# A change to a kernel

A Trainium2 kernel in raw Bass. Each change is traced through the code before it is run; then its result is given, and at the end why.

## The inputs

From the reference program:

~~~python
D_MODEL = 1024
BATCH = 1
SEQ = 512
DEPTH = 2
DEC_BATCH = 1
DEC_SEQ = 256
PAST_LEN = 128
N_MIXERS = 2
N_A = (DEPTH + 1) // 2
N_B = DEPTH // 2
CHUNK = 64
EPS = 1e-6
MLSTM_HEADS = 4
MLSTM_QK = D_MODEL // 2
MLSTM_V = D_MODEL
MLSTM_DK = MLSTM_QK // MLSTM_HEADS
MLSTM_DV = MLSTM_V // MLSTM_HEADS
MLSTM_IN = 2 * MLSTM_QK + 2 * MLSTM_V + 4 * MLSTM_HEADS
M_INIT = -1e30
GLA_HEADS = 4
GLA_K = D_MODEL // 2
GLA_V = D_MODEL
GLA_DK = GLA_K // GLA_HEADS
GLA_DV = GLA_V // GLA_HEADS
GLA_RANK = 16
GLA_TAU = 16.0
GLA_IN = 2 * GLA_K + 2 * GLA_V + 2 * GLA_RANK
D_FF = ((8 * D_MODEL // 3 + 255) // 256) * 256
kernel_name = "bidir_mlstm_gla_hybrid_encoder"
_drawn_inputs = setup_inputs
def setup_inputs(seed: int = 0) -> dict:
    key = jax.random.key(seed)
    ks = jax.random.split(key, 20)
    f32 = jnp.float32
    nrm = lambda k, s, sc: jax.random.normal(k, s, f32) * sc
    gate_offset = jnp.repeat(jnp.array([0.0, 3.0, 0.0, 3.0], f32), MLSTM_HEADS)
    return {
        "x_prompt": nrm(ks[0], (BATCH, SEQ, D_MODEL), 1.0),
        "x_sample": nrm(ks[1], (DEC_BATCH, DEC_SEQ, D_MODEL), 1.0),
        "norm_mix_g": 1.0 + nrm(ks[2], (DEPTH, D_MODEL), 0.02),
        "norm_ffn_g": 1.0 + nrm(ks[3], (DEPTH, D_MODEL), 0.02),
        "norm_final_g": 1.0 + nrm(ks[4], (D_MODEL,), 0.02),
        "mlstm_w_in": nrm(ks[5], (N_A, D_MODEL, MLSTM_IN), D_MODEL ** -0.5),
        "mlstm_b_gate": gate_offset + nrm(ks[6], (N_A, 4 * MLSTM_HEADS), 0.1),
        "mlstm_head_g": 1.0 + nrm(ks[7], (N_A, MLSTM_V), 0.02),
        "mlstm_w_out": nrm(ks[8], (N_A, MLSTM_V, D_MODEL), MLSTM_V ** -0.5),
        "gla_w_in": nrm(ks[9], (N_B, D_MODEL, GLA_IN), D_MODEL ** -0.5),
        "gla_w_a2": nrm(ks[10], (N_B, 2, GLA_RANK, GLA_K), GLA_RANK ** -0.5),
        "gla_b_a": nrm(ks[11], (N_B, 2, GLA_K), 0.1),
        "gla_head_g": 1.0 + nrm(ks[12], (N_B, GLA_V), 0.02),
        "gla_w_out": nrm(ks[13], (N_B, GLA_V, D_MODEL), GLA_V ** -0.5),
        "ffn_w_gu": nrm(ks[14], (DEPTH, D_MODEL, 2 * D_FF), D_MODEL ** -0.5),
        "ffn_w_down": nrm(ks[15], (DEPTH, D_FF, D_MODEL), D_FF ** -0.5),
    }
def setup_inputs(seed=0):
    import zlib
    import numpy as np
    out = dict(_drawn_inputs(seed))
    spreads = {}
    factors = {'norm_ffn_g': 2.774,
     'norm_final_g': 2.872,
     'mlstm_head_g': 3.997,
     'gla_b_a': 2.954,
     'gla_head_g': 6.312}
    for name, (base, spread) in spreads.items():
        noise = np.random.default_rng([zlib.crc32(name.encode()), seed]).standard_normal(out[name].shape)
        drawn = base * np.exp(spread * noise) if base else spread * noise
        out[name] = __import__('jax').numpy.asarray(drawn.astype(out[name].dtype))
    for name, factor in factors.items():
        out[name] = (out[name] * factor).astype(out[name].dtype)
    return out
~~~

## The kernel

This version passes the check below. Parts that the changes do not touch are left out, as marked.

~~~python
from contextlib import ExitStack
import concourse.bass as bass
from concourse import mybir
F32 = mybir.dt.float32
F32R = mybir.dt.float32r
ALU = mybir.AluOpType
ACT = mybir.ActivationFunctionType
P = 128
SEQS = (512, 256)
T = sum(SEQS)
HT = T // 2
TT = T // P
D = 1024
KC = D // P
NH = 4
DK = 128
DV = 256
QK = NH * DK
DFF = 2816
W = 256
EPS = 1e-6
M_INIT = -1e30
GLA_TAU = 16.0
RANK = 16
PIVOT = P // 2 - 1
BLOCKS = (8, 8, 6)
PAIRS = 25
PQ, PK, PV_, PO, POUT = 0, 1, 2, 4, 6
PGU, PDN = (8, 14, 20), (12, 18, 23)
FFP = sum(BLOCKS) // 2
X_BANK = [(1, 2, 3, 4, 5, 6, 7, 1), (5, 6, 7, 2, 5, 6, 7, 2)]
NORM_S = (0, 32, 48, 80)
Y_S = (16, 64)
FIRST_T = (0, 0, 0, 0, 4, 4)
LAST_T = (3, 3, 3, 3, 5, 5)
OUTS = [(0, 0), (0, 1), (0, 2), (0, 3), (1, 3), (1, 2), (1, 1), (1, 0), (0, 4), (0, 5), (1, 5), (1, 4)]
TURN_AT, SCORES_AT = (4, 6), 7
OUT_BANKS = [b if b == 4 or h % 2 == 0 else 13 - b
             for h in range(NH) for b in (6, 7, 4, 6, 7, 4, 6, 7, 4, 6, 7, 6)]
PIECES = [[(0, j) for j in range(4)], [(1, j) for j in range(4)], [(0, 4), (0, 5), (1, 4), (1, 5)]]
UPD = ((0, 1, 2, 4), (3, 2, 1, 5))
TURN = (3, 2, 4, 7)
def span(d, j):
    if d == 0:
        return j * P, (LAST_T[j] + 1 - j) * P
    return FIRST_T[j] * P, (j + 1 - FIRST_T[j]) * P
def offsets():
    out, at = {}, [0, 0]
    for d in range(2):
        for j in range(TT):
            out[d, j] = at[d]
            at[d] += span(d, j)[1]
    assert at[0] == at[1]
    return out, at[0]
OFF, PW = offsets()
def build(nc, x_prompt, x_sample, norm_mix_g, norm_ffn_g, norm_final_g,
# ... lines 57 to 63 left out
    with ExitStack() as ctx:
        def sb(name, shape, dt=F32, to=ctx):
            return to.enter_context(nc.sbuf_tensor(name, shape, dt))
        def sem(name):
            return ctx.enter_context(nc.semaphore(name))
# ... lines 69 to 121 left out
        HR = 2 * T + TT * (DV + 1)
# ... lines 123 to 144 left out
        bank = [ctx.enter_context(nc.psum_tensor(f"bank{i}", [P, 512], F32)) for i in range(8)]
# ... lines 146 to 173 left out
        a_hi_done, a_ready = sem("a_hi_done"), sem("a_ready")
        st_ready, cm_ready, exp_done, mask_done, p_ready = (
            sem("st_ready"), sem("cm_ready"), sem("exp_done"), sem("mask_done"), sem("p_ready"))
        pv_ready, den_step, fin_done = sem("pv_ready"), sem("den_step"), sem("fin_done")
        hsq_done, hln_done, hrstd_done, hsn_done, tr_ready = (
# ... lines 179 to 195 left out
            def load_x(t):
                src = x_prompt[0, t * P:(t + 1) * P, :] if t < 4 else x_sample[0, (t - 4) * P:(t - 3) * P, :]
                sp.dma_start(xs[:, t, :], src).then_inc(x_loaded[t], 16)
# ... lines 199 to 206 left out
            def load_w(q, s, src, wait=True):
                if wait:
                    sp.wait_ge(w_lo_ready, 2 * q + s - 1)
                sp.dma_start(raw[s][:, 0:src.shape[1], :], src).then_inc(raw_loaded[s], 16)
# ... lines 211 to 225 left out
                with sp.Fori(0, 2) as i:
                    for s in range(2):
                        load_w(i + q0 + POUT, s, w_out[L][:, :, bass.ds(i * (2 * W) + s * W, W)])
                if L == 0:
                    sp.wait_ge(gw_lo, 2)
                    sp.dma_start(gate_raw[:, :, :], w_in[1][:, :, 3072:3104]).then_inc(gate_w_loaded, 16)
                for b, nb in enumerate(BLOCKS):
                    c0 = sum(BLOCKS[:b])
                    with sp.Fori(0, nb // 2) as i:
                        for s in range(2):
                            load_w(i + q0 + PGU[b], s, w_gu[L][:, :, bass.ds(i * W + (s * DFF + c0 * P), W)])
                    with sp.Fori(0, 2) as i:
                        for s in range(2):
                            load_w(i + q0 + PDN[b], s, w_dn[L][:, c0:c0 + nb, bass.ds(i * (2 * W) + s * W, W)])
                    if L == 0 and b == 0:
                        sp.wait_ge(a2_zero, 1)
                        for k in range(3):
                            for d in range(2):
                                p0 = 32 * k + RANK * d
                                sp.dma_start(w_a2_raw[p0:p0 + RANK, d, :], gla_w_a2[0, d]).then_inc(a2_loaded, 16)
            for t in range(TT):
                for hf in range(2):
                    sp.wait_ge(fin_copied[hf], t + 1)
                dst = y_prompt[0, t * P:(t + 1) * P, :] if t < 4 else y_sample[0, (t - 4) * P:(t - 3) * P, :]
                sp.dma_start(dst, y_tok[:, t, :]).then_inc(y_stored, 16)
            sp.wait_ge(y_stored, 16 * TT)
        @block.tensor
        def _(pe):
            def mm(out, lhsT, rhs, start, stop):
                return nc.tensor.matmul(out, lhsT, rhs, start=start, stop=stop)
            def side_by_side(groups, parts, half, kdim, before=None, k_from=0, k_end=True):
                r_hi, r_lo = parts
                lasts = []
                for k in range(k_from, kdim):
                    if before is not None:
                        before(k)
                    r0, r1 = r_hi(k)[:, halves[half]], r_lo(k)[:, halves[half]]
                    end = k == kdim - 1 and k_end
                    for out, wh, wl in groups:
                        mm(out, wh(k), r0, k == 0, False)
                        mm(out, wh(k), r1, False, False)
                        last = mm(out, wl(k), r0, False, end)
                        if end:
                            lasts.append(last)
                return lasts
            h_parts = (lambda k: h_hi[:, k, :]), (lambda k: h_lo[:, k, :])
            y_parts_ = (lambda k: y_hi[k]), (lambda k: y_lo[k])
            a_parts = (lambda k: a_hi[:, k, :]), (lambda k: a_lo[:, k, :])
            def tile_begin(q, s):
                pe.wait_ge(w_lo_ready, 2 * q + s + 1)
                pe.wait_ge(taken[s], 4 * q)
            def of_tile(s, g):
                cs = slice(g % 2 * P, (g % 2 + 1) * P)
                return bank[4 * s + g][:, 0:HT], lambda k: w_hi[s][:, k, cs], lambda k: w_lo[s][:, k, cs]
            def tile_group(s, g, parts, kdim, before=None):
                last, = side_by_side([of_tile(s, g)], parts, g // 2, kdim, before)
                last.then_inc(mm_done[s], 1)
            def tile_seq(q, s, parts, kdim, before=(None,) * 4, hook=None):
                hook = hook or {}
                tile_begin(q, s)
                for g in range(4):
                    tile_group(s, g, parts, kdim, before[g])
                    if g in hook:
                        hook[g]()
            def sum_squares(e, half):
                if e == 0:
                    pe.wait_ge(x_diag, 3 * (half + 1))
                else:
                    pe.wait_ge(sq_acc, 16 * e - 2 + 2 * half)
                mm(bank[3 * half][:, 0:HT], ones[:, :], sq_sum[:, half, :], True, True).then_inc(ss_done, 1)
            def parts_of(e, half):
                def before(k):
                    pe.wait_ge(lo_ready, NORM_S[e] + 8 * half + k + 1)
                return before
            pe.wait_ge(consts, 4)
            pe.wait_ge(vec_loaded, 16 * 8)
            nc.tensor.transpose(bank[7][:, 0:64], vec_rows[:, :], ident[0:64, 0:64]).then_inc(vec_t, 1)
            def x_chunks(half):
                for t in range(3):
                    pe.wait_ge(x_loaded[3 * half + t], 16)
                for c in range(KC):
                    j = 8 * half + c
                    if j == 6:
                        pe.wait_ge(vec_ready, 1)
                    if j == 7:
                        pe.wait_ge(x_taken, 1)
                    if half:
                        pe.wait_ge(x_taken, max(8, j - 3))
                    for t in range(3):
                        last = nc.tensor.transpose(bank[X_BANK[half][c]][:, t * P:(t + 1) * P],
                                                   xs[:, 3 * half + t, c * P:(c + 1) * P], ident[:, :])
                    last.then_inc(x_t, 1)
                    if j == 3:
                        sum_squares(0, 0)
            x_chunks(0)
            def mlstm(q0):
                q1 = q0 + POUT
                pe.wait_ge(taken[0], 4 * q1)
                pe.wait_ge(taken[1], 4 * q1)
                def scores(h, tiles):
                    if h and tiles[0] == 0:
                        pe.wait_ge(p_ready, 12 * (h - 1) + 8)
                        if h >= 2:
                            pe.wait_ge(ht_ready, Y_S[0] + 4 * (h - 1))
                    if h and tiles[0] == 4:
                        pe.wait_ge(fin_done, 12 * (h - 1) + 9)
                    for j in tiles:
                        first, last_t = FIRST_T[j] * P, (LAST_T[j] + 1) * P
                        out = bank[j][:, :] if j < 4 else bank[4][:, (j - 4) * 256:(j - 3) * 256]
                        mm(out, k_of[h][:, j * P:(j + 1) * P], q_of[h][:, first:last_t], True, True
                           ).then_inc(st_ready, 1)
                def maxima(h, piece):
                    n = 3 * h + piece
                    if n:
                        pe.wait_ge(exp_done, 4 * n)
                    for d, cs, at_c in ([(0, slice(0, 512), 0)], [(1, slice(0, 512), 0)],
                                        [(0, slice(512, T), 0), (1, slice(512, T), 256)])[piece]:
                        r = 32 * d + h
                        last = mm(bank[5][:, at_c:at_c + cs.stop - cs.start],
                                  sel[:, r:r + 1].to_broadcast([100, P]), rows_m[:, cs], True, True)
                    last.then_inc(cm_ready, 1)
                def output(h, i):
                    d, t = OUTS[i]
                    n = 12 * h + i
                    b = OUT_BANKS[n]
                    if b in OUT_BANKS[:n]:
                        before = max(m for m in range(n) if OUT_BANKS[m] == b)
                        pe.wait_ge(fin_done, before + 1)
                    pe.wait_ge(p_ready, 12 * h + (t + 1 if i < 4 else 8 if i < 8 else 12))
                    if b == 4:
                        pe.wait_ge(p_ready, 12 * (h + 1))
                    js = range(FIRST_T[t], t + 1) if d == 0 else range(t, LAST_T[t] + 1)
                    for j in js:
                        at_c = OFF[d, j] + t * P - span(d, j)[0]
                        last = mm(bank[b][:, 0:DV + 1], decay[:, h % 2, d, at_c:at_c + P],
                                  v_all[:, h, j, :], j == js[0], j == js[-1])
                    last.then_inc(pv_ready, 1)
                def turn(h, g, b):
                    half, cc = g // 2, g % 2
                    pe.wait_ge(hsn_done, TT * (h + 1))
                    for t in range(3):
                        last = nc.tensor.transpose(bank[b][:, t * P:(t + 1) * P],
                                                   hs_m[:, h % 2, 3 * half + t, cc * P:(cc + 1) * P], ident[:, :])
                    last.then_inc(tr_ready, 1)
                pe.wait_ge(v_ones, 1)
                scores(0, range(TT))
                for piece in range(3):
                    maxima(0, piece)
                for h in range(NH):
                    for i in range(12):
                        output(h, i)
                        if h + 1 < NH and i % 4 == 0:
                            maxima(h + 1, i // 4)
                        if h and i in TURN_AT:
                            pe.wait_ge(p_ready, 12 * h + 8)
                            for g in range(2):
                                turn(h - 1, 2 * TURN_AT.index(i) + g, 2 * TURN_AT.index(i) + g)
                        if h + 1 < NH and i == SCORES_AT:
                            scores(h + 1, range(4))
                    if h + 1 < NH:
                        scores(h + 1, (4, 5))
                pe.wait_ge(ht_ready, Y_S[0] + 4 * (NH - 1))
                return lambda g: turn(NH - 1, g, 4 + g)
            def logit(h, d, half, b):
                mm(bank[b][:, 0:HT], w_a2[:, d, h * DK:(h + 1) * DK], rows_g[:, halves[half]], True, True
                   ).then_inc(z_ready, 1)
            def gla(q0):
                q1 = q0 + POUT
                pe.wait_ge(taken[0], 4 * q1)
                pe.wait_ge(taken[1], 4 * q1)
                def gate_logits(h):
                    if h >= 2:
                        pe.wait_ge(state_step, 8 * (h - 1))
                        pe.wait_ge(a_taken, 3 * (h - 1))
                        pe.wait_ge(kt_taken, 2 * (h - 1))
                        if h >= 3:
                            pe.wait_ge(ht_ready, Y_S[1] + 4 * (h - 2))
                    for d in range(2):
                        for half in range(2):
                            logit(h, d, half, 3 * d + half)
                def chunk_scores(h, g):
                    if g < 2 and h >= 2:
                        pe.wait_ge(ht_ready, Y_S[1] + 4 * (h - 2) + 2)
                    if g == 0 and h:
                        pe.wait_ge(a_taken, 3 * h)
                    if g == 1:
                        pe.wait_ge(z_taken, 4 * min(h + 2, NH))
                    if g == 2:
                        pe.wait_ge(a_taken, 3 * h + 1)
                    for i in range(2):
                        for d in range(2):
                            ts = slice((2 * g + i) * P, (2 * g + i + 1) * P)
                            last = mm(bank[2 + g % 2][:, (2 * i + d) * P:(2 * i + d + 1) * P],
                                      ke[:, h % 2, d, ts], qe[:, h % 2, d, ts], True, True)
                    last.then_inc(a_mm, 1)
                def keys_by_token(h, d):
                    if d == 0:
                        pe.wait_ge(z_taken, 4 * min(h + 2, NH))
                        if h >= 2:
                            pe.wait_ge(ht_ready, Y_S[1] + 4 * (h - 2) + 3)
                    if d == 1 and h:
                        pe.wait_ge(hsn_done, TT * (NH + h))
                    for i, t in enumerate(UPD[d]):
                        last = nc.tensor.transpose(bank[4 + 3 * d][:, i * P:(i + 1) * P],
                                                   ke[:, h % 2, d, t * P:(t + 1) * P], ident[:, :])
                    last.then_inc(kt_ready, 1)
                def updates(h, d):
                    pe.wait_ge(kt_taken, 2 * h + d + 1)
                    if d == 0 and h:
                        pe.wait_ge(hsn_done, TT * (NH + h - 1) + 4)
                    if d == 1:
                        pe.wait_ge(z_taken, 4 * min(h + 2, NH))
                        pe.wait_ge(state_step, 8 * h)
                    for i, t in enumerate(UPD[d]):
                        last = mm(bank[5 - 5 * d + i // 2][:, (i % 2) * DV:(i % 2 + 1) * DV], k_tok[:, d, i, :],
                                  v_all[:, h, t, 0:DV], True, True)
                        if i % 2:
                            last.then_inc(u_ready, 1)
                def outputs(h, g):
                    n = 3 * h + g
                    pe.wait_ge(a_summed, n + 1)
                    if g == 0:
                        pe.wait_ge(state_step, 8 * (h + 1))
                    if g == 2 and h:
                        pe.wait_ge(ht_ready, Y_S[1] + 4 * h)
                    for i in range(2):
                        t = 2 * g + i
                        ts = slice(t * P, (t + 1) * P)
                        ops = [(a_sb[:, g, i, 0, :], v_all[:, h, t, 0:DV])]
                        if t != FIRST_T[t]:
                            ops.append((qe[:, h % 2, 0, ts], s_piv[:, 0, UPD[0].index(t - 1), :]))
                        if t != LAST_T[t]:
                            ops.append((qe[:, h % 2, 1, ts], s_piv[:, 1, UPD[1].index(t + 1), :]))
                        for k, (a, b_) in enumerate(ops):
                            last = mm(bank[5 + g][:, i * DV:(i + 1) * DV], a, b_, k == 0, k == len(ops) - 1)
                    last.then_inc(o_mm, 1)
                def turn(h, g, b):
                    half, cc = g // 2, g % 2
                    pe.wait_ge(hsn_done, TT * (NH + h) + 3 * (half + 1))
                    for t in range(3):
                        last = nc.tensor.transpose(bank[b][:, t * P:(t + 1) * P],
                                                   hs_g[h % 2][:, 3 * half + t, cc * P:(cc + 1) * P], ident[:, :])
                    last.then_inc(tr_ready, 1)
                gate_logits(1)
                for h in range(NH):
                    pe.wait_ge(qk_ready, 4 * (h + 1))
                    chunk_scores(h, 0)
                    chunk_scores(h, 1)
                    for d in range(2):
                        keys_by_token(h, d)
                    chunk_scores(h, 2)
                    if h:
                        pe.wait_ge(a_taken, 3 * h + 2)
                        turn(h - 1, 0, 3)
                    for d in range(2):
                        updates(h, d)
                    if h:
                        pe.wait_ge(a_taken, 3 * h + 3)
                        pe.wait_ge(kt_taken, 2 * h + 2)
                        for g in range(1, 4):
                            turn(h - 1, g, TURN[g])
                    outputs(h, 0)
                    outputs(h, 1)
                    if h + 2 < NH:
                        gate_logits(h + 2)
                    outputs(h, 2)
                pe.wait_ge(a_taken, 3 * NH)
                return lambda g: turn(NH - 1, g, 4 + g)
            for L in range(2):
                q0 = PAIRS * L
                e = 2 * L
                pe.wait_ge(gw_lo, L + 2)
                def gates_and(half, gs=()):
                    gates = (bank[4 + half][:, 0:HT], lambda k: g_hi[:, k, :], lambda k: g_lo[:, k, :])
                    lasts = side_by_side([gates] + [of_tile(0, g) for g in gs], h_parts, half, KC, parts_of(e, half))
                    lasts[0].then_inc(gate_mm, 1)
                    for last in lasts[1:]:
                        last.then_inc(mm_done[0], 1)
                if L == 0:
                    pe.wait_ge(x_taken, 5)
                    gates_and(0)
                    x_chunks(1)
                    sum_squares(e, 1)
                    tile_begin(q0, 0)
                    pe.wait_ge(ln_done, 1)
                    tile_group(0, 0, h_parts, KC)
                    tile_group(0, 1, h_parts, KC)
                    pe.wait_ge(x_taken, 16)
                    gates_and(1, (2, 3))
                    pe.wait_ge(gate_rows, 2)
                    tile_seq(q0, 1, h_parts, KC)
                else:
                    tile_begin(q0, 0)
# ... lines 519 to 563 left out
                def y_before(half):
                    def before(k):
                        pe.wait_ge(lo_ready, Y_S[L] + 4 * (k // 2) + 2 * half + k % 2 + 1)
                    return before
# ... lines 568 to 579 left out
                def first_sum(q, e):
                    pe.wait_ge(taken[0], 4 * (q + 1))
                    sum_squares(e, 0)
# ... lines 583 to 608 left out
                    def a_before(half):
                        def before(k):
                            pe.wait_ge(a_ready, f0 + 4 * (k // 2) + 2 * half + k % 2 + 1)
                        return before
# ... lines 613 to 651 left out
        def _(act):
            def split(q, s, wait=True):
                act.wait_ge(raw_loaded[s], 16 * (q + 1))
                if wait:
                    act.wait_ge(mm_done[s], 4 * q)
                nc.scalar.copy(w_hi[s][:, :, :], raw[s][:, :, :]).then_inc(w_hi_ready, 1)
            def high(s, out):
                act.wait_ge(ht_ready, s + 1)
                nc.scalar.copy(out, ht[:, s % 4, :]).then_inc(hi_ready, 1)
            def log_exp_table():
                nc.scalar.preload_act_table_set("natural_log_exp_and_others")
            def norm_rstd(e, half):
                act.wait_ge(ss_done, 2 * e + half + 1)
                nc.scalar.activation(rstd[:, half, :], bank[3 * half][:, 0:HT], ACT.Ln,
                                     bias=eps_col[:, 0:1], scale=1.0 / D).then_inc(ln_done, 1)
                act.wait_ge(ln_done, 2 * e + half + 1)
                nc.scalar.activation(rstd[:, half, :], rstd[:, half, :], ACT.Exp, scale=-0.5).then_inc(rstd_done, 1)
            def norm_high(e, half, chunks=range(KC)):
                for c in chunks:
                    high(NORM_S[e] + 8 * half + c, h_hi[:, c, halves[half]])
            def norm(e, q=None):
                for half in range(2):
                    norm_rstd(e, half)
                    if e < 4:
                        norm_high(e, half)
                    if half == 0 and q is not None:
                        split(q, 1)
            def y_high(L, h, g):
                high(Y_S[L] + 4 * h + g, y_hi[2 * h + g % 2][:, halves[g // 2]])
            def take(q, s, g):
                act.wait_ge(mm_done[s], 4 * q + (g + 1))
                return bank[4 * s + g][:, 0:HT]
# ... lines 684 to 699 left out
            def mlstm():
                log_exp_table()
                act.wait_ge(cols_ready, 2)
                def decays(h, piece):
                    n = 3 * h + piece
                    act.wait_ge(cm_ready, n + 1)
                    if h >= 2:
                        act.wait_ge(pv_ready, 12 * (h - 1))
                    for d, j in PIECES[piece]:
                        t0, w = span(d, j)
                        c0 = t0 if piece < 2 else t0 - 512 + 256 * d
                        nc.scalar.activation(decay[:, h % 2, d, OFF[d, j]:OFF[d, j] + w], bank[5][:, c0:c0 + w],
                                             ACT.Exp, bias=cols[:, j, 32 * d + h:32 * d + h + 1],
                                             scale=-1.0).then_inc(exp_done, 1)
                for piece in range(3):
                    decays(0, piece)
                for h in range(NH):
                    if h + 1 < NH:
# ... lines 718 to 734 left out
            def softplus(h, d, out):
                n = 2 * h + d
                act.wait_ge(z_abs, n + 1)
                nc.scalar.activation(out, out, ACT.Exp).then_inc(z_exp, 1)
                act.wait_ge(z_exp, n + 1)
                nc.scalar.activation(out, out, ACT.Ln, bias=ones[:, 0:1]).then_inc(z_ln, 1)
            def gla():
                def take_scores(h, g):
                    n = 3 * h + g
                    act.wait_ge(a_mm, n + 1)
                    if h:
                        act.wait_ge(o_mm, n - 2)
                    nc.scalar.copy(a_sb[:, g], bank[2 + g % 2][:, :]).then_inc(a_taken, 1)
                def take_keys(h, d):
                    n = 2 * h + d
                    act.wait_ge(kt_ready, n + 1)
                    if h:
                        act.wait_ge(u_ready, 2 * n - 2)
                    nc.scalar.copy(k_tok[:, d], bank[4 + 3 * d][:, :]).then_inc(kt_taken, 1)
# ... lines 754 to 767 left out
                def first_states(h, d):
                    n = 2 * h + d
                    if h and d == 0:
                        act.wait_ge(o_mm, 3 * h)
                    act.wait_ge(e_ready, 6 * h + 3 * d + 1)
                    for i in (0, 3):
                        act.wait_ge(u_ready, 2 * n + 1 + i // 2)
                        t = UPD[d][i]
                        nc.scalar.mul(s_piv[:, d, i, :], bank[5 - 5 * d + i // 2][:, (i % 2) * DV:(i % 2 + 1) * DV],
                                      step_exp[:, d, t - d:t - d + 1]).then_inc(first_state, 1)
# ... lines 778 to 826 left out
            def input_squares(half):
                for t in range(3 * half, 3 * half + 3):
                    act.wait_ge(x_loaded[t], 16)
                    if t:
                        act.wait_ge(x_sq_done, t)
                    nc.scalar.activation(w_hi[1][:, 0:D // W, :], xs[:, t, :].rearrange("p (k n) -> p k n", n=W),
                                         ACT.Square, accum_out=x_sq[:, t:t + 1]).then_inc(x_sq_done, 1)
# ... lines 834 to 853 left out
                    q = q0 + kind
                    for s in range(2):
                        for g in range(4):
                            h = 2 * s + g % 2
                            src = take(q, s, g)
                            dst = (k_of if kind else q_of)[h][:, halves[g // 2]]
                            ins = nc.scalar.mul(dst, src, 1.0 if kind else float(DK) ** -0.5)
                            ins.then_inc(taken[s], 1)
                            if s == 1 and g == 0:
                                split(q + 1, 0)
                    if kind == 0:
                        split(q + 1, 1)
                if L == 0:
                    act.wait_ge(gate_rows, 2)
                    nc.scalar.activation(g_soft[64:100, :], g_pre[64:100, :], ACT.Abs).then_inc(gate_act, 1)
                    act.wait_ge(gate_act, 1)
                    nc.scalar.activation(g_soft[64:100, :], g_soft[64:100, :], ACT.Exp, scale=-1.0).then_inc(gate_act, 1)
                    act.wait_ge(gate_act, 2)
                    nc.scalar.activation(g_soft[64:100, :], g_soft[64:100, :], ACT.Ln,
                                         bias=ones[64:100, 0:1]).then_inc(gate_act, 1)
                    act.wait_ge(gate_dve, 11)
                    nc.scalar.activation(g_cols[64:100, :], g_log[0:36, :], ACT.Exp, scale=-1.0).then_inc(gate_act, 1)
                if L == 1:
                    log_exp_table()
                    softplus(0, 0, ht[:, 2:4, :])
                with act.Fori(0, 2) as i:
                    for s in range(2):
                        q = i + q0 + PV_
                        if s == 0:
                            split(q, 1)
                        else:
                            split(q + 1, 0)
                        for g in range(3):
                            act.wait_ge(mm_done[s], 4 * q + (g + 1 + (g == 2)))
                            dst = v_all[:, bass.ds(i * 2 + s, 1), 2 * g:2 * g + 2, 0:DV]
                            src = bank[4 * s + g][:, :].rearrange("p (a t n) -> p a t n", a=1, t=2)
                            nc.scalar.copy(dst, src).then_inc(taken[s], 2 if g == 2 else 1)
                if L == 0:
                    act.wait_ge(cols_ready, 2)
                else:
                    log_exp_table()
                    softplus(0, 1, ht[:, 2:4, :])
                with act.Fori(0, 2) as i:
                    for s in range(2):
                        q = i + q0 + PO
                        if s == 0:
                            split(q, 1)
                        else:
                            split(q + 1, 0)
                        for g in range(4):
                            src = take(q, s, g)
                            dst = o_gate[:, bass.ds(i * 4 + (2 * s + g % 2), 1), halves[g // 2]]
                            nc.scalar.activation(dst, src, ACT.Silu if L else ACT.Sigmoid).then_inc(taken[s], 1)
                (gla if L else mlstm)()
                split(q0 + POUT + 1, 0)
                split(q0 + POUT + 1, 1)
                split(q0 + PGU[0], 0)
                norm(2 * L + 1, q0 + PGU[0])
                for b, nb in enumerate(BLOCKS):
                    with act.Fori(0, nb // 2) as i:
                        q = i + q0 + PGU[b]
                        for g in range(4):
                            act.wait_ge(taken[1], 4 * q + (g - 3))
                            src = take(q, 0, g)
                            nc.scalar.activation(sg[:, g, :], src, ACT.Silu).then_inc(taken[0], 1)
                        split(q + 1, 0)
                        split(q + 1, 1)
                    if L == 0 and b == 0:
                        act.wait_ge(gate_w_loaded, 32)
                        act.wait_ge(gw_zero, 2)
                        src = gate_raw[:, :, :].rearrange("p k (b r) -> p k b r", b=1)
                        dst = g_hi[:, :, :].rearrange("p k (b r) -> p k b r", b=4)[:, :, 0:3, :]
                        nc.scalar.copy(dst, src.to_broadcast([P, KC, 3, 2 * RANK])).then_inc(gw_hi, 1)
                    if L == 0 and b == 1:
                        act.wait_ge(a2_loaded, 16 * 6)
                        act.wait_ge(gw_lo, 3)
                        nc.scalar.copy(w_a2[:, :, :], w_a2_raw[:, :, :]).then_inc(a2_split, 1)
                    if b < 2:
                        with act.Fori(0, 2) as i:
                            for s in range(2):
                                split(i + q0 + PDN[b] + 1, s)
                    else:
                        split(q0 + PDN[b] + 1, 0)
                        split(q0 + PDN[b] + 1, 1)
                        if L == 0:
                            split(PAIRS, 0)
                if L == 0:
                    norm(2, PAIRS)
            nc.scalar.preload_act_table(ACT.Sqrt)
            act.wait_ge(sq_acc, 63)
            for half in range(2):
                if half == 1:
                    act.wait_ge(taken[1], 8 * PAIRS)
                    nc.scalar.activation(sq_new[:, :], xT[:, KC - 1, halves[1]], ACT.Square).then_inc(last_sq, 1)
                ts = slice(3 * half, 3 * half + 3)
                act.wait_ge(tok_sum, half + 1)
                nc.scalar.activation(rms[:, 0, ts], bank[0 if half == 0 else 5][:, ts], ACT.Sqrt,
                                     bias=eps_col[:, 0:1], scale=1.0 / D).then_inc(rms_done, 1)
                for t in range(3 * half, 3 * half + 3):
                    act.wait_ge(rms_inv, half + 1)
                    act.wait_ge(fin_t, 2 * t + 1)
                    nc.scalar.mul(y_tok[:, t, 0:512], bank[1 + 2 * t % 4][:, :], rms[:, 1, t:t + 1]
                                  ).then_inc(fin_copied[0], 1)
        @block.vector
        def _(dve):
            V = nc.vector
            def split(q, s):
                dve.wait_ge(w_hi_ready, 2 * q + s + 1)
                V.tensor_tensor(w_lo[s][:, :, :], raw[s][:, :, :], w_hi[s][:, :, :].bitcast(F32),
                                ALU.subtract).then_inc(w_lo_ready, 1)
            def ring(s):
                if s >= 4:
                    dve.wait_ge(lo_ready, s - 3)
            def norm_half(e, half, chunks=range(KC)):
                dve.wait_ge(rstd_done, 2 * e + half + 1)
                for c in chunks:
                    s = NORM_S[e] + 8 * half + c
                    ring(s)
                    V.scalar_tensor_tensor(out=ht[:, s % 4, :], in0=xT[:, c, halves[half]], scalar=gain[e][:, c:c + 1],
                                           in1=rstd[:, half, :], op0=ALU.mult, op1=ALU.mult).then_inc(ht_ready, 1)
            def add_residual(q, s, g, c):
                dve.wait_ge(mm_done[s], 4 * q + (g + 1))
                dve.wait_ge(taken[s], 4 * q + g)
                hs = halves[g // 2]
                if isinstance(c, int):
                    x, src = xT[:, c, hs], bank[4 * s + g][:, 0:HT]
                else:
                    x = xT[:, bass.ds(c, 1), hs]
                    src = bank[4 * s + g][:, 0:HT].rearrange("p (a n) -> p a n", a=1)
                V.tensor_tensor(x, x, src, ALU.add).then_inc(taken[s], 1)
            def y_take(L, h, g, b):
                s = Y_S[L] + 4 * h + g
                c = 2 * h + g % 2
                dve.wait_ge(tr_ready, 16 * L + 4 * h + g + 1)
                ring(s)
                V.scalar_tensor_tensor(out=ht[:, s % 4, :], in0=bank[b][:, 0:HT], scalar=head_g[L][:, c:c + 1],
                                       in1=o_gate[:, c, halves[g // 2]], op0=ALU.mult,
                                       op1=ALU.mult).then_inc(ht_ready, 1)
            def mlstm():
                row = (lambda d, h: 32 * d + h)
                def weights(h, k, piece):
                    n = 12 * h + 4 * piece + k
                    d, j = PIECES[piece][k]
                    t0, w = span(d, j)
                    dve.wait_ge(mask_done, n + 1)
                    dve.wait_ge(st_ready, TT * h + (4 if piece < 2 else 6))
                    first = FIRST_T[j] * P
                    src = bank[j][:, t0 - first:t0 - first + w] if j < 4 else \
                        bank[4][:, (j - 4) * 256 + t0 - first:(j - 4) * 256 + t0 - first + w]
                    at_d = decay[:, h % 2, d, OFF[d, j]:OFF[d, j] + w]
                    V.tensor_tensor(at_d, at_d, src, ALU.mult).then_inc(p_ready, 1)
                def denominator(n):
                    d, t = OUTS[n % 12]
                    b, dn = bank[OUT_BANKS[n]], den[:, n % 2, :]
                    r = 64 + row(d, n // 12)
                    def largest():
                        dve.wait_ge(pv_ready, n + 1)
                        if n >= 2:
                            dve.wait_ge(fin_done, n - 1)
                        V.tensor_scalar(dn[:, 0:1], b[:, DV:DV + 1], -1.0, cols[:, t, r:r + 1], ALU.mult, ALU.max
                                        ).then_inc(den_step, 1)
                    def inverse():
                        dve.wait_ge(den_step, 3 * n + 1)
                        V.tensor_scalar(dn[:, 0:1], b[:, DV:DV + 1], dn[:, 0:1], None, ALU.max).then_inc(den_step, 1)
                        dve.wait_ge(den_step, 3 * n + 2)
                        V.reciprocal(dn[:, 1:2], dn[:, 0:1]).then_inc(den_step, 1)
                    return largest, inverse
                def finish(n):
                    d, t = OUTS[n % 12]
                    b, dn = bank[OUT_BANKS[n]], den[:, n % 2, :]
                    out = hs_m[:, n // 12 % 2, t, :]
                    dve.wait_ge(den_step, 3 * n + 3)
                    if d == 0:
                        if n >= 24:
                            dve.wait_ge(tr_ready, 4 * (n // 12 - 1))
                        V.tensor_scalar(out, b[:, 0:DV], dn[:, 1:2], None, ALU.mult).then_inc(fin_done, 1)
                    else:
                        dve.wait_ge(fin_done, 12 * (n // 12) + OUTS.index((0, t)) + 1)
                        V.scalar_tensor_tensor(out=out, in0=b[:, 0:DV], scalar=dn[:, 1:2], in1=out,
                                               op0=ALU.mult, op1=ALU.add).then_inc(fin_done, 1)
                for piece in range(2):
                    for k in range(4):
                        weights(0, k, piece)
                for h in range(NH):
                    for k in range(4):
                        weights(h, k, 2)
                    for i in range(12):
                        n = 12 * h + i
                        if h and i - 1 in TURN_AT:
                            for g in range(2):
                                g += 2 * TURN_AT.index(i - 1)
                                y_take(0, h - 1, g, g)
                        largest, inverse = denominator(n)
                        after_scores = h + 1 < NH and i == SCORES_AT + 1
                        if after_scores:
                            finish(n - 1)
                            for k in range(4):
                                weights(h + 1, k, 0)
                        largest()
                        if i and not after_scores:
                            finish(n - 1)
                        inverse()
                        if h + 1 < NH and i > SCORES_AT + 1:
                            for k in ((0, 1), (2,), (3,))[i - SCORES_AT - 2]:
                                weights(h + 1, k, 1)
                    finish(12 * h + 11)
                split(POUT, 1)
                for g in range(4):
                    y_take(0, NH - 1, g, 4 + g)
            def logits(h, d, banks, out):
                for half in range(2):
                    dve.wait_ge(z_ready, 4 * h + 2 * d + half + 1)
                    V.tensor_scalar(out[half], bank[banks[half]][:, 0:HT],
                                    b_a[:, 4 * d + h:4 * d + h + 1], None, ALU.add).then_inc(z_taken, 1)
            def minus_abs(h, d, z, out):
                dve.wait_ge(z_taken, 2 * (2 * h + d) + 2)
                V.scalar_tensor_tensor(out=out, in0=z, scalar=-1.0, in1=z, op0=ALU.mult, op1=ALU.min
                                       ).then_inc(z_abs, 1)
            def log_gates(h, d, z, soft, sums):
                dve.wait_ge(z_ln, 2 * h + d + 1)
                V.scalar_tensor_tensor(out=soft, in0=z, scalar=0.0, in1=soft, op0=ALU.min, op1=ALU.subtract
                                       ).then_inc(lg_ready, 1)
                dve.wait_ge(lg_ready, 2 * h + d + 1)
                if h:
                    dve.wait_ge(e_ready, 6 * h)
                for t in range(TT):
                    lo = t * P
                    ts = slice(lo, lo + P) if d == 0 else slice(lo + P - 1, lo - 1 if t else None, -1)
                    V.tensor_tensor_scan(sums[:, ts], ones[:, :], soft[:, ts], 0.0,
                                         ALU.mult, ALU.add).then_inc(scanned, 1)
            def pivots(h, d, sums):
                dve.wait_ge(scanned, TT * (2 * h + d + 1))
                n = 2 * h + d
                b_t = sums.rearrange("p (c t) -> p c t", t=P)
                end = P - 1 if d == 0 else 0
                V.tensor_copy(piv[:, d, :], b_t[:, :, PIVOT]).then_inc(piv_ready, 1)
                dve.wait_ge(piv_ready, n + 1)
                if h:
                    dve.wait_ge(e_ready, 6 * h)
                cur, nxt = slice(d, TT - 1 + d), slice(1 - d, TT - d)
                V.tensor_tensor(step_log[:, d, 0, :], b_t[:, cur, end], piv[:, d, cur], ALU.subtract
                                ).then_inc(step_ready, 1)
                dve.wait_ge(step_ready, 2 * n + 1)
                V.tensor_tensor(step_log[:, d, 1, :], step_log[:, d, 0, :], piv[:, d, nxt], ALU.add
                                ).then_inc(step_ready, 1)
                c = piv[:, d, :].rearrange("p (c a) -> p c a", a=1).to_broadcast([P, TT, P])
                V.tensor_tensor(b_t, b_t, c, ALU.subtract
                                ).then_inc(centred, 1)
            def gla():
                def states(h, d):
                    n = 2 * h + d
                    dve.wait_ge(e_ready, 6 * h + 3 * d + 1)
                    u = [bank[5 - 5 * d + i // 2][:, (i % 2) * DV:(i % 2 + 1) * DV] for i in range(4)]
                    f = [step_exp[:, d, t - d:t - d + 1] for t in UPD[d]]
                    st = state[:, d, :]
                    for i in (1, 2):
                        dve.wait_ge(first_state, 2 * n + i)
                        if i == 2:
                            dve.wait_ge(state_step, 4 * n + 2)
                        V.tensor_tensor(st, s_piv[:, d, i - 1, :], u[i], ALU.add).then_inc(state_step, 1)
                        dve.wait_ge(state_step, 4 * n + 2 * i - 1)
                        V.tensor_scalar(s_piv[:, d, i, :], st, f[i], None, ALU.mult).then_inc(state_step, 1)
                def sum_directions(h, g):
                    n = 3 * h + g
                    dve.wait_ge(a_masked, 2 * n + 2)
                    a = a_sb[:, g]
                    V.tensor_tensor(a[:, :, 0, :], a[:, :, 0, :], a[:, :, 1, :], ALU.add).then_inc(a_summed, 1)
                def take_outputs(h, g):
                    dve.wait_ge(hrstd_done, NH + 3 * h + g + 1)
                    if h >= 2:
                        dve.wait_ge(tr_ready, 16 + 4 * (h - 1))
                    for i in range(2):
                        t = 2 * g + i
                        V.tensor_scalar(hs_g[h % 2][:, t, :], bank[5 + g][:, i * DV:(i + 1) * DV],
                                        head_rstd[:, h % 2, t:t + 1], None, ALU.mult).then_inc(hsn_done, 1)
                def head_logits(h, ds=range(2)):
                    if h >= 2:
                        dve.wait_ge(kt_ready, 2 * (h - 1))
                    for d in ds:
                        logits(h, d, (3 * d, 3 * d + 1), [ke[:, h % 2, d, hs] for hs in halves])
                for d in range(2):
                    dve.wait_ge(e_ready, 3 * d + 3)
                    k_of_0 = ke[:, 0, d, :]
                    V.tensor_tensor(k_of_0, k_of_0, k_of[0], ALU.mult).then_inc(qk_ready, 1)
                    head_logits(1, (d,))
                for h in range(NH):
                    sl = (h + 1) % 2
                    more = h + 1 < NH
                    if more:
                        if h:
                            dve.wait_ge(o_mm, 3 * h)
# ... lines 1145 to 1179 left out
            def input_half(half):
                for t in range(3):
                    dve.wait_ge(x_sq_done, 3 * half + t + 1)
                    V.tensor_scalar(sq_sum[:, half, t * P:(t + 1) * P], ident[:, :],
                                    x_sq[:, 3 * half + t:3 * half + t + 1], None, ALU.mult).then_inc(x_diag, 1)
                for c in range(KC):
                    dve.wait_ge(x_t, 8 * half + c + 1)
                    V.tensor_copy(xT[:, c, halves[half]], bank[X_BANK[half][c]][:, 0:HT]).then_inc(x_taken, 1)
# ... lines 1188 to 1202 left out
            def gates_taken(L, half):
                dve.wait_ge(gate_mm, 2 * L + half + 1)
                if L == 0:
                    dve.wait_ge(bias_loaded, 64)
                    V.tensor_scalar(g_pre[0:100, halves[half]], bank[4 + half][0:100, 0:HT],
                                    gate_bias[0:100, 0:1], None, ALU.add).then_inc(gate_rows, 1)
                else:
                    src, dst = bank[4 + half][:, 0:HT], rows_g[:, halves[half]]
                    V.tensor_copy(dst, src[0:96, :]).then_inc(rows_hi, 1)
                    dve.wait_ge(rows_hi, half + 3)
                    V.tensor_tensor(dst[64:96, :], src[64:96, :], dst[64:96, :].bitcast(F32), ALU.subtract
                                    ).then_inc(gate_rows, 1)
# ... lines 1215 to 1223 left out
                    def step(ins):
                        ins.then_inc(gate_dve, 1)
# ... lines 1226 to 1252 left out
                def first_gates(d):
                    flat = ht[:, :, :].rearrange("p a n -> p (a n)")
                    minus_abs(0, d, flat[:, 0:T], flat[:, T:2 * T])
                    log_gates(0, d, flat[:, 0:T], flat[:, T:2 * T], b0_sum[:, d, :])
                    pivots(0, d, b0_sum[:, d, :])
# ... lines 1258 to 1276 left out
                def last_pair(q, c, e):
                    for g in range(4):
                        add_residual(q, 0, g, c + g % 2)
                    split(q + 1, 0)
                    for g in range(3):
                        add_residual(q, 1, g, c + 2 + g % 2)
                    norm_half(e, 0)
                    add_residual(q, 1, 3, c + 3)
                    split(q + 1, 1)
                    if e == 2:
                        gates_taken(1, 0)
                    norm_half(e, 1)
                def final_pair(q):
                    def scaled(c, half):
                        V.tensor_scalar(y_fin[:, c, halves[half]], xT[:, c, halves[half]], gain[4][:, c:c + 1], None,
                                        ALU.mult).then_inc(fin_scaled, 1)
# ... lines 1293 to 1302 left out
                def pair(q, c):
                    for g in range(4):
                        add_residual(q, 0, g, c + g % 2)
                    split(q + 1, 0)
                    for g in range(4):
                        add_residual(q, 1, g, c + (2 + g % 2))
                    split(q + 1, 1)
# ... lines 1310 to 1353 left out
        def _(pool):
            G = nc.gpsimd
            sq_steps = [1]
            def square(src, first, half, n):
                if first:
                    G.tensor_tensor(sq_sum[:, half, :], src, src, ALU.mult).then_inc(sq_acc, 1)
                    return
                pool.wait_ge(sq_acc, n)
                G.tensor_tensor(sq_new[:, :], src, src, ALU.mult).then_inc(sq_mul, 1)
                sq_steps[0] += 1
                pool.wait_ge(sq_mul, sq_steps[0])
                G.tensor_tensor(sq_sum[:, half, :], sq_sum[:, half, :], sq_new[:, :], ALU.add).then_inc(sq_acc, 1)
            def low(s, out, hi):
                pool.wait_ge(hi_ready, s + 1)
                G.tensor_tensor(out, ht[:, s % 4, :], hi.bitcast(F32), ALU.subtract).then_inc(lo_ready, 1)
            def norm_low(e, half):
                for c in range(KC):
                    low(NORM_S[e] + 8 * half + c, h_lo[:, c, halves[half]], h_hi[:, c, halves[half]])
            def y_low(L, h, g):
                c, hs = 2 * h + g % 2, halves[g // 2]
                low(Y_S[L] + 4 * h + g, y_lo[c][:, hs], y_hi[c][:, hs])
            def squares(q, e):
                for n in range(16 if e < 4 else 15):
                    i, s, g = n // 8, n // 4 % 2, n % 4
                    c = 4 * i + 2 * s + g % 2
                    if n == 15:
                        norm_low(e, 0)
                    if c == 0:
                        pool.wait_ge(ss_done, 2 * (e - 1) + g // 2 + 1)
                    pool.wait_ge(taken[s], 4 * (q + i) + g + 1)
                    square(xT[:, c, halves[g // 2]], c == 0, g // 2, 16 * (e - 1) + n)
                if e < 4:
                    norm_low(e, 1)
            def causal(ap, d, tiles, done):
                sign = 1 if d == 0 else -1
                pat = [[sign, P]] if tiles == 1 else [[0, tiles], [sign, P]]
                G.affine_select(out=ap, in_=ap, pattern=pat, compare_op=ALU.is_ge, fill=0.0, base=0,
                                channel_multiplier=-sign).then_inc(done, 1)
            def mlstm():
                def masks(h, piece):
                    for k, (d, j) in enumerate(PIECES[piece]):
                        pool.wait_ge(exp_done, 12 * h + 4 * piece + k + 1)
                        c = OFF[d, j] + (0 if d == 0 else span(d, j)[1] - P)
                        causal(decay[:, h % 2, d, c:c + P], d, 1, mask_done)
                for piece in range(3):
                    masks(0, piece)
                for h in range(NH):
                    if h + 1 < NH:
# ... lines 1402 to 1414 left out
                def scale_qk(h, d):
                    for i, (part, of) in enumerate(((qe, q_of), (ke, k_of))[:2 if h else 1]):
                        pool.wait_ge(e_ready, 6 * h + 3 * d + i + 2)
                        p = part[:, h % 2, d, :]
                        G.tensor_tensor(p, p, of[h], ALU.mult).then_inc(qk_ready, 1)
                def masks(h, g):
                    n = 3 * h + g
                    pool.wait_ge(a_taken, n + 1)
                    for d in range(2):
                        causal(a_sb[:, g, :, d, :], d, 2, a_masked)
# ... lines 1425 to 1470 left out
_INS = ["x_prompt", "x_sample", "norm_mix_g", "norm_ffn_g", "norm_final_g", "mlstm_w_in", "mlstm_b_gate",
        "mlstm_head_g", "mlstm_w_out", "gla_w_in", "gla_w_a2", "gla_b_a", "gla_head_g", "gla_w_out",
        "ffn_w_gu", "ffn_w_down"]
_OUTS = [(1, SEQS[0], D), (1, SEQS[1], D)]
def kernel(**inputs):
# ... lines 1476 to 1480 left out
    for name in _INS:
        a = _np.ascontiguousarray(inputs[name])
        arrays[f"in_{name}_dram"] = a
        args.append(nc.dram_tensor(f"in_{name}_dram", a.shape, mybir.dt.from_np(a.dtype), kind="ExternalInput").ap())
    for i, shape in enumerate(_OUTS):
        args.append(nc.dram_tensor(f"out_{i}_dram", shape, F32, kind="ExternalOutput").ap())
# ... lines 1487 to 1490 left out
~~~

## The check

Each version is built for the chip and then run in the instruction-level simulator with its race detector on. The run must end, and the outputs must be finite and agree with the reference within bounds. A version can fail by a data race, a semaphore race, a deadlock, NaN or inf, wrong values, a read of memory that it has not written, or a refusal by the build. The simulator fills memory that was never written with NaN and refuses most reads of bytes that still belong to an earlier tile.

## Change 1, to the kernel above

~~~diff
--- before.py
+++ after.py
@@ -368,9 +368,11 @@
                                                    hs_m[:, h % 2, 3 * half + t, cc * P:(cc + 1) * P], ident[:, :])
                     last.then_inc(tr_ready, 1)
                 pe.wait_ge(v_ones, 1)
-                scores(0, range(TT))
-                for piece in range(3):
-                    maxima(0, piece)
+                maxima(0, 0)
+                scores(0, range(4))
+                maxima(0, 1)
+                scores(0, (4, 5))
+                maxima(0, 2)
                 for h in range(NH):
                     for i in range(12):
                         output(h, i)
@@ -996,7 +998,7 @@
                     d, j = PIECES[piece][k]
                     t0, w = span(d, j)
                     dve.wait_ge(mask_done, n + 1)
-                    dve.wait_ge(st_ready, TT * h + (4 if piece < 2 else 6))
+                    dve.wait_ge(st_ready, TT * h + (j + 1 if j < 4 else TT))
                     first = FIRST_T[j] * P
                     src = bank[j][:, t0 - first:t0 - first + w] if j < 4 else \
                         bank[4][:, (j - 4) * 256 + t0 - first:(j - 4) * 256 + t0 - first + w]
~~~

### Trace

1. The hunks in order.
   - PE, start of `mlstm`: `scores(0, range(TT))` followed by three `maxima` becomes `maxima(0, 0)`, scores 0–3, `maxima(0, 1)`, scores 4–5, `maxima(0, 2)`. It touches banks 0–4 (scores), bank 5 (maxima), and `st_ready`, `cm_ready`, `exp_done`.
   - DVE, `weights`: the `st_ready` threshold changes from `TT*h + (4 if piece < 2 else 6)` to `TT*h + (j + 1 if j < 4 else TT)`. It touches reads of banks 0–4 and in-place writes of `decay`.

2. Does the first maxima lose a wait? At h = 0, `scores` takes neither `if h` branch, so it waited for nothing. The waits ahead of both orders are `taken[0]` and `taken[1]` at `4 * q1`, then `v_ones`. Bank 5 is tile group s = 1, g = 1, and its last readers are covered by `taken[1]`. ACT increments `taken` for the PO pairs only after `act.wait_ge(cols_ready, 2)`, so whatever ordered `rows_m` before still does. The writer of `rows_m` is left out, but no wait stood in the moved scores.

3. Bank 5 reuse. `maxima(0, 0)` has n = 0 and makes `cm_ready` 1. `decays(0, 0)` reads bank 5 four times and brings `exp_done` to 4. `maxima(0, 1)` waits for 4 before overwriting. `decays(0, 1)` brings it to 8, and `maxima(0, 2)` waits for 8. Its two matmuls take columns 0–255 and 256–511, and only the last increments, to 3. TensorE matmuls complete in program order, so that one increment covers both.

4. Can the interleaving lock? PE stops at `exp_done >= 4` after scores 0–3. ACT needs only `cm_ready >= 1`, already issued; the `pv_ready` wait starts at h = 2. PE then issues scores 4–5 and stops at 8, which needs only `cm_ready` 2. DVE's piece 0 needs masks from Pool, which follow `exp_done`, and `st_ready` 1–4, issued before the first stop. Piece 2 needs `st_ready` 6, issued before `maxima(0, 2)`. No cycle forms.

5. The new thresholds at h = 0. `scores` increments once per tile: j = 0 gives 1, j = 3 gives 4, j = 4 gives 5, j = 5 gives 6. `weights(0, 0, 0)` waits for 1 and reads bank 0; k = 3 waits for 4 and reads bank 3. Each of these banks is filled by a single matmul, so j + 1 marks it complete. Piece 2 has j = 4, 5, 4, 5 and waits for 6 each time.

6. Would tile 4 collide in its bank? Tiles 4 and 5 share bank 4 in columns 0–255 and 256–511. The Trainium skill's PSUM page states that two engines on one bank and quadrant collide even at disjoint columns. A threshold of 5 would allow that; the line gives TT = 6 for both. While DVE reads bank 0, PE may write banks 1–4 and ACT may read bank 5, which are different banks.

7. A middle and the last head. Before `scores(1, range(4))` the count is 6, because scores 4–5 of head 0 precede it. Tile 0 makes it 7, and `weights(1, 0, 0)` waits for 6 + 1. For h = 3, scores 0–3 make 19, 20, 21, 22 and the waits are 19–22; scores 4–5 reach 24, and piece 2 waits for 24. Earlier heads cannot satisfy these early, since head 2 ends at 18.

8. Did the old wait of 4 protect something else through `p_ready`? Reuse of banks 0–3 by `turn` or later `scores` waits for `12 * h + 8`, after all eight DVE reads. Bank 4 in `output` waits for `12 * (h + 1)`. `output(h, 0)` may start at one weight, but in program order it is behind the relevant scores on the same PE.

9. Did anything depend on `cm_ready` 1 implying that head 0's scores had completed? `decays(0, 0)` now writes `decay` slot 0 while scores read `k_of[0]` and `q_of[0]`. A hazard needs these to share bytes. The allocation lines are left out; the printed names are separate, and `q_of`/`k_of` of later heads are live beside both `decay` slots. In `decay` itself, the bank-to-weights write still follows `mask_done`. Exponentials and parts of `mlstm` on ACT and Pool are left out and remain undecided.

10. Each new operand is an old call with old arguments, and no space is added. The riskiest access is DVE reading bank j while PE goes on to the next tile; in-order matmul completion and one bank per tile close it, with `else TT` closing bank 4. The remaining doubt is hidden aliasing. The forecast is that the version passes.

Verdict before the run: it passes the check (chance of passing: 92 in 100).

### Result

The version passed the check.

## Why change 1 passed

A near version failed with a data race:

~~~text
PsumBankConflict: PSUM bank conflict (core 0): DVE READ(bank4) and the earlier PE WRITE(bank4) both use PSUM bank 4, partitions 0-31, and nothing orders them: the earlier instruction is PE instruction #1495 and engine DVE is only synchronized with PE instructions through #1494.
Prior Instruction I-1663 :  PE Matmult out=[dt.float32@bank4_set+256:[[512, 128], [1, 256]]] in=[dt.float32@qkv_set+3590:[[12312, 128], [1, 256]], dt.float32@qkv_set+4486:[[12312, 128], [1, 128]]] start_tensor_calc=True stop_tensor_calc=True tile_size=(128, 128) tile_position=(0, 0)  update:S[st_ready]++1
[cut]
~~~

From that version to this one:

~~~diff
--- before.py
+++ after.py
@@ -369,7 +369,9 @@
                     last.then_inc(tr_ready, 1)
                 pe.wait_ge(v_ones, 1)
-                scores(0, range(TT))
-                for piece in range(3):
-                    maxima(0, piece)
+                maxima(0, 0)
+                scores(0, range(4))
+                maxima(0, 1)
+                scores(0, (4, 5))
+                maxima(0, 2)
                 for h in range(NH):
                     for i in range(12):
@@ -997,5 +999,5 @@
                     t0, w = span(d, j)
                     dve.wait_ge(mask_done, n + 1)
-                    dve.wait_ge(st_ready, TT * h + j + 1)
+                    dve.wait_ge(st_ready, TT * h + (j + 1 if j < 4 else TT))
                     first = FIRST_T[j] * P
                     src = bank[j][:, t0 - first:t0 - first + w] if j < 4 else \
~~~

The place most likely to break was bank 4. `scores` writes tile 4 into columns 0–255 and tile 5 into columns 256–511, each with its own `st_ready` increment. The deciding rule, in both the message and the skill's PSUM page, is that two engines on one bank and quadrant must be ordered even when their columns differ.

The near version waited for `TT * h + j + 1`, which for tile 4 is 6h + 5. DVE could therefore read tile 4 while tile 5 was still being written. The message shows this: the unordered PE write is at `bank4_set+256`, and DVE is synchronized only through #1494. With `HR` = 3078, its `q_of` offset 3590 is 3078 + 512 and its `k_of` offset 4486 is 3078 + 768 + 640, which is head 1, tile 5. The DVE read is likely `weights(1, 0, 2)`; the message does not name it.

Head 0 was ordered anyway, because `maxima(0, 2)` follows all its scores and feeds the exponentials. For head 1, `maxima(1, 2)` is issued before `scores(h + 1, (4, 5))`, so only the `st_ready` wait orders the pair.

`(j + 1 if j < 4 else TT)` gives 6h + 6 for both tiles. Tiles 0–3 have one bank and one matmul each, so j + 1 is enough there. The reordered start is sound through the `exp_done` waits of 4 and 8.

The trace in hindsight. The forecast was right. Step 6 decided it: it named the one-per-tile threshold for tile 4 as a collision in bank 4 and the `else TT` that prevents it, which is the near version's fault. Its literal 5 is head 0's value, where `maxima(0, 2)` orders the pair anyway; the collision needs a later head, where the threshold is 6h + 5. Steps 3 and 4 closed the new maxima order, with `exp_done` 4 and 8. Step 7's counts recount correctly: 7 for head 1 tile 0, 19–22 and 24 for head 3. Steps 2 and 9 partly rested on left-out lines: the writer of `rows_m`, the allocation of `decay`, `q_of` and `k_of`, and parts of `mlstm`. The pass settles those doubts for the checker only; nothing was run on a chip.

To carry over. When a wait for a whole group of matmuls is narrowed to one per tile, check which tiles share a PSUM bank and quadrant: the reader of any of them must wait for the group's last write to that bank, unless PE waits for the reader before that write, and a later head may lack the indirect ordering that covers the first.
